# A change to a kernel

A Trainium2 kernel in raw Bass. Each change is traced through the code before it is run; then its result is given, and at the end why.

## The inputs

From the reference program:

~~~python
D_MODEL = 1024
BATCH = 1
SEQ = 512
DEPTH = 1
DEC_BATCH = 8
DEC_SEQ = 8
PAST_LEN = 1024
PAGE_SIZE = 128
C_CONV = 512
CONV_K = 31
N_HEADS = 8
N_KV = 2
HEAD_DIM = 64
HPG = N_HEADS // N_KV
CMP_BLOCK = 32
CMP_STRIDE = 16
CMP_RATIO = CMP_BLOCK // CMP_STRIDE
SEL_BLOCK = 64
N_SEL = 16
WINDOW = 512
Q_BLOCK = 128
ROPE_THETA = 10000.0
FORCE_BONUS = 1000.0
NEG_INF = -1e30
N_GROUPS = 4
EXP_PER_GROUP = 8
N_EXPERTS = N_GROUPS * EXP_PER_GROUP
TOP_K_IN_GROUP = 2
D_EXPERT = 128
EPS = 1e-6
KV_W = N_KV * HEAD_DIM
IN_SPLITS = (2 * C_CONV, N_HEADS * HEAD_DIM, KV_W, KV_W, KV_W, KV_W, KV_W, KV_W, 3 * N_HEADS, 2 * D_MODEL)
IN_COLS = sum(IN_SPLITS)
kernel_name = 'hybrid_conformer_nsa_hmoe_step'
~~~

The reference program's inputs, by name, type and shape:

~~~text
x_prompt: float32 [1, 512, 1024]
x_sample: float32 [8, 8, 1024]
cache_k_cmp: float32 [1, 80, 128, 2, 64]
cache_v_cmp: float32 [1, 80, 128, 2, 64]
cache_k_sel: float32 [1, 80, 128, 2, 64]
cache_v_sel: float32 [1, 80, 128, 2, 64]
state_k_win: float32 [1, 8, 512, 2, 64]
state_v_win: float32 [1, 8, 512, 2, 64]
state_conv: float32 [1, 8, 30, 512]
page_table: int32 [8, 8]
g_mix: float32 [1, 1024]
w_in: float32 [1, 1024, 4376]
w_dw: float32 [1, 31, 512]
b_dw: float32 [1, 512]
conv_norm_g: float32 [1, 512]
conv_norm_b: float32 [1, 512]
w_conv_out: float32 [1, 512, 1024]
w_ck1: float32 [1, 32, 64, 64]
b_ck1: float32 [1, 64]
w_ck2: float32 [1, 64, 64]
w_cv1: float32 [1, 32, 64, 64]
b_cv1: float32 [1, 64]
w_cv2: float32 [1, 64, 64]
w_nsa_out: float32 [1, 512, 1024]
w_o: float32 [1, 1024, 1024]
g_ffn: float32 [1, 1024]
w_rg: float32 [1, 1024, 4]
b_rg: float32 [1, 4]
w_re: float32 [1, 1024, 32]
b_re: float32 [1, 32]
w_gate: float32 [1, 32, 1024, 128]
w_up: float32 [1, 32, 1024, 128]
w_down: float32 [1, 32, 128, 1024]
g_final: float32 [1024]
~~~

## The kernel

This version passes the check below. Parts that the changes do not touch are left out, as marked.

~~~python
from contextlib import ExitStack
import numpy as np
import concourse.bass as bass
from concourse import mybir
F32 = mybir.dt.float32
BF16 = mybir.dt.bfloat16
I32 = mybir.dt.int32
U16 = mybir.dt.uint16
U32 = mybir.dt.uint32
ALU = mybir.AluOpType
ACT = mybir.ActivationFunctionType
AX = mybir.AxisListType
P = 128
D = 1024
KD = D // P
SEQ, DB, DS = 512, 8, 8
NS_TOK = DB * DS
T = SEQ + NS_TOK
NT = (T + P - 1) // P
# ... lines 20 to 22 left out
CC = C // P
# ... lines 24 to 26 left out
NKV = 2
# ... lines 28 to 39 left out
STR_S = DB * PAST // 16
STR_P = SEQ // 16
STR = STR_S + STR_P
NE = 32
NG = 4
EPG = 8
NR = NG + NE
F = 128
EPS = 1e-6
NEG = -1e30
U0, Q0, KV0, NG0, MG0, NCOL = 0, 1024, 1536, 2304, 2328, 4376
KVN = MG0 - KV0
# ... lines 52 to 72 left out
assert len(set(ORDER)) == len(ORDER)
JOB = {name: n for n, name in enumerate(ORDER)}
HOMES = {"sel": 0, "pt": 0, "small": 1, "pt2": 1, "imp": 1, "pcn": 2, "head": 2, "out": 3, "turn": 3}
PLACE, USED = [], [0] * SLOTS
for n, name in enumerate(ORDER):
# ... lines 78 to 85 left out
J_OUT = len(ORDER)
# ... lines 87 to 90 left out
LATE = [("wo", QT), ("wa", 0), ("n2", QT), ("wa", 1), ("lg", QT), ("wa", 2), ("wa", 3), ("wb", 0)]
for i in range(1, QT):
    LATE += [("wb", i), ("n2", i - 1), ("lg", i - 1)]
LATE += [("n2", QT - 1), ("lg", QT - 1)]
LATE_TILES = [QT, 0, 1, 2, 3]
JOB.update({name: J_OUT + 2 * KD + n for n, name in enumerate(LATE)})
J_POS = J_OUT + 2 * KD + len(LATE)
J_INV = J_POS + 1
J_MOE = J_INV + 1
BR = 64
# ... lines 101 to 109 stand in the diff
    o = a["outs"]
    with ExitStack() as ctx:
        def sem(name):
            return ctx.enter_context(nc.semaphore(name))
        def sb(name, shape, dt=F32):
            return ctx.enter_context(nc.sbuf_tensor(name, shape, dt))
        ps = ctx.enter_context(nc.psum_tensor("ps", [P, SLOTS, 1024], F32))
        def slot(j):
            return ps[:, home_of(j)[0], :]
        filled = [sem(f"filled{s}") for s in range(SLOTS)]
        emptied = [sem(f"emptied{s}") for s in range(SLOTS)]
        def count(j, it, per):
            return home_of(j)[1] if it is None else it * (per // SLOTS) + home_of(j)[1]
# ... lines 123 to 135 left out
        def take(eng, *jobs, it=None, per=0):
            highest(eng, filled, [want(j, it, per, 1) for j in jobs])
# ... lines 138 to 141 left out
        def give(ins, j):
            ins.then_inc(emptied[home_of(j)[0]], 1)
        PAIRS = DB // 2
        class Steps:
            def __init__(self, eng, s):
                self.eng, self.s, self.n, self.base = eng, s, 0, None
            def do(self, ins):
                self.n += 1
                ins.then_inc(self.s, 1)
                self.sync()
            def mark(self, ins):
                self.n += 1
                ins.then_inc(self.s, 1)
            def sync(self):
                v = self.n if self.base is None else self.base + self.n
                self.eng.wait_ge(self.s, v)
            def begin(self, it, per):
                self.per, self.n0 = per, self.n
                self.base = it * per
            def end(self, trips):
                assert self.n - self.n0 == self.per, (self.s, self.n - self.n0)
                self.n = self.n0 + self.per * trips
                self.base = None
# ... lines 165 to 167 left out
        keep1 = sb("keep1", [P, NT * KVN + NT * 2 * P])
        keep2 = sb("keep2", [P, CC * (PAD + SEQ) + CC * DB * (PAD + DS) + 2 * T])
        cv = sb("cv", [P, CC, T])
        oT = sb("oT", [P, HPG, T])
        keep3 = sb("keep3", [P, 4124])
        gates = sb("gates", [P, NT, 3 * NH])
        gS = sb("gS", [P, DB // 2, 3])
        ident = sb("ident", [P, P])
        identb = sb("identb", [P, P], BF16)
        causal = sb("causal", [P, P], BF16)
        cmask = sb("cmask", [P, QT, 32], BF16)
        rmask = sb("rmask", [P, 2, DS], BF16)
        ovl = sb("ovl", [HD, NSELB])
        jidx = sb("jidx", [P, NSELB])
        bonus = sb("bonus", [P, NSELB])
        anyok = sb("anyok", [P, 1])
        onesC = sb("onesC", [P, P])
        N_VEC = 2 * KD + 3 * CC
        vecs = sb("vecs", [P, N_VEC])
        gmix, gffn = vecs[:, 0:KD], vecs[:, KD:2 * KD]
        bdw, cng, cnb = (vecs[:, 2 * KD + n * CC:2 * KD + (n + 1) * CC] for n in range(3))
        gffn2 = sb("gffn2", [P, KD])
        b1 = sb("b1", [HD, 2])
        w2 = sb("w2", [HD, 2, HD])
        pidx = sb("pidx", [P, DB // 2 + 2 * DB], I32)
        gidx = sb("gidx", [P, DB // 2 + 2 * DB], I32)
        pmod = sb("pmod", [P, 4])
        ss = sb("ss", [P, 3, 8])
        rs = sb("rs", [P, 3, 8])
        mhalf = sb("mhalf", [P, 8])
# ... lines 198 to 204 stand in the diff
            base = arena[:, :] if base is None else base
            n = 1
            for x in shape:
                n *= x
            v = base[0:parts, at:at + n]
            if len(shape) == 2:
                v = v.rearrange("p (a b) -> p a b", b=shape[1])
            if len(shape) == 3:
                v = v.rearrange("p (a b c) -> p a b c", b=shape[1], c=shape[2])
            if len(shape) == 4:
                v = v.rearrange("p (a b c d) -> p a b c d", b=shape[1], c=shape[2], d=shape[3])
            return v
# ... lines 217 to 226 left out
        mg_flat = mgT[:, :, :].rearrange("p a b -> p (a b)")
# ... lines 228 to 284 left out
        wco = cut(0, CC, D, base=k1)
        wno = [cut(1024 * c, D, base=k2) for c in range(3)] + [cut(12700, D)]
        gfin = cut(3072, D, base=k2)
        mt = cut(11072, 2, T)
        wo = [cut(KD * 512 * n, KD, 512) for n in range(2)]
        xs2 = cut(0, NT, D, base=k1)
# ... lines 291 to 315 stand in the diff
        hid = [cut(13312 + P * s, P) for s in range(2)]
        hidT = [cut(13568 + P * s, P) for s in range(2)]
        got = [cut(0, NT, D, base=k1), cut(0, NT, D)]
        best_g, best = room(NT, 8), room(NT, 8)
        which_g, which = room(NT, 8).bitcast(U32), room(NT, 8).bitcast(U32)
        block_id, rows64 = room(NBLK), room(BR)
        token_hi, q_id = room(2 * NT), room(1)
        slot_at, block_no, row_no = room(2 * NT), room(2 * NT), room(2 * NT)
        slot_i, block_i = slot_at.bitcast(I32), block_no.bitcast(I32)
        found = room(5, NPAIR)
        xT_flat = xT[:, :, :].rearrange("p a b -> p (a b)")
        in_row = cut(0, NT * BR, base=cv_flat).bitcast(BF16).rearrange("p (x r) -> p x r", r=BR)
        in_block = cut(NT * BR, NT * NBLK, base=cv_flat).bitcast(BF16).rearrange("p (x b) -> p x b", b=NBLK)
        codes = cut(NT * (BR + NBLK), 2 * NT * NBLK, base=cv_flat).bitcast(BF16).rearrange("p (x c b) -> p x c b", c=2, b=NBLK)
# ... lines 330 to 343 stand in the diff
        s_const = sem("s_const")
        s_x = sem("s_x")
        s_x_tile = [sem(f"s_x_tile{i}") for i in range(NT)]
        s_wkv = [sem(f"s_wkv{n}") for n in range(KD // 2)]
# ... lines 348 to 413 left out
        s_we = [sem(f"s_we{s}") for s in range(HOMES_W)]
        s_wd = [sem(f"s_wd{s}") for s in range(HOMES_W)]
# ... lines 416 to 422 left out
        s_eid = sem("s_eid")
# ... lines 424 to 437 left out
        s_diag = sem("s_diag")
# ... lines 439 to 465 left out
        idx_loads = [(pidx[n * 64:(n + 1) * 64, r:r + 1], pt[2 * r + n, :].unsqueeze(1).to_broadcast([NPG, 8]).unsqueeze(2)) for n in range(2) for r in range(DB // 2)]
        quad_pt = pt.rearrange("b (h p) -> p (b h)", h=2)
        idx_loads += [(pidx[n * 32:(n + 1) * 32, DB // 2:], quad_pt[n:n + 1, :].to_broadcast([32, 2 * DB])) for n in range(4)]
        ALL_CONST = 16 * len(consts)
        firsts, at = [(ident[:, :], a["c_ident"])], 0
        for name in ("g_mix", "g_ffn", "b_dw", "conv_norm_g", "conv_norm_b"):
            n = KD if name.startswith("g_") else CC
            firsts.append((vec_rows[at:at + n, :], a[name].rearrange("l (k p) -> (l k) p", p=P)))
            at += n
        def more_blocks(eng):
            n = 2 * NUSUAL - NE
            return eng.value_load(eid[0:1, n:n + 1], min_val=0, max_val=NE)
        LAST_TILES = list(range(NT))
        FINALS = [0, 2, 1, 3, QT]
        ON_PE, SUMS = (1, 3), (0, 2, QT)
# ... lines 481 to 488 stand in the diff
        class Unit:
            def __init__(self, u):
                self.u = u
                self.c, self.qt, self.brs = units[u]
# ... lines 493 to 510 left out
        def _(sp):
# ... lines 512 to 594 left out
            take(sp, JOB["turn", PAIRS - 1])
            sp.wait_ge(s_scaled, 5 * PAIRS)
            sp.wait_ge(s_cn, CC)
            for i in range(QT):
# ... lines 599 to 612 stand in the diff
            sp.dma_start(gfin, a["g_final"].rearrange("(o n) -> o n", o=1).to_broadcast([P, D])).then_inc(s_gfin, 16)
            for x in range(2):
                gate_up(x)
                down(x)
            sp.wait_ge(s_merged, KD)
            with nc.allow_non_contiguous_dma(reason="a few columns"):
                sp.dma_start(wr[:, :, 0:NG], a["w_rg"][0].rearrange("(k p) n -> p k n", p=P)).then_inc(s_wr, 16)
            sp.dma_start(wr[:, :, NG:NR], a["w_re"][0].rearrange("(k p) n -> p k n", p=P)).then_inc(s_wr, 16)
            sp.dma_start(brow[:, 0:NG], a["b_rg"].to_broadcast([P, NG])).then_inc(s_wr, 16)
            sp.dma_start(brow[:, NG:NR], a["b_re"].to_broadcast([P, NE])).then_inc(s_wr, 16)
            sp.dma_start(tri, a["c_tri"]).then_inc(s_wr, 16)
            sp.dma_start(cidx, a["c_idx"].to_broadcast([P, N_CIDX])).then_inc(s_wr, 16)
            gate_up(2)
            down(2)
            down(3)
            for x in (9, 10):
                gate_up(x)
                down(x)
# ... lines 631 to 635 left out
            gate_up(3)
            gate_up(4)
# ... lines 638 to 640 left out
            down(4)
            gate_up(5)
            down(5)
            rows_kept(QT - 1)
            take(sp, JOB["lg", QT - 1])
            gate_up(6)
            down(6)
            down(7)
            sp.wait_ge(s_scat, 16 * NT)
            gate_up(7)
# ... lines 651 to 690 stand in the diff
            next_down(2 * NUSUAL - 2)
# ... lines 692 to 697 stand in the diff
                    gate_up(x, e)
                    freed(x, 3)
                    down(x, e)
            for s in range(2):
                sp.wait_ge(s_ye[s], 16 * ((NUSUAL + 1 - s) // 2))
# ... lines 703 to 707 left out
            for n, i in enumerate(FINALS[:-1]):
                sp.wait_ge(s_final, n + 1)
                sp.dma_start(o["y_prompt"][0, i * P:(i + 1) * P, :], h[:, i, :]).then_inc(s_out, 16)
            for n, c in enumerate(HALVES):
# ... lines 712 to 718 left out
        def on(t, i):
            return slice(0, TS[i])
# ... lines 721 to 742 left out
        def _(pool):
# ... lines 744 to 755 left out
            def rope(i):
# ... lines 757 to 761 left out
                for g in range(NKV):
# ... lines 763 to 770 left out
                    ins = nc.gpsimd.tensor_tensor(y[:, :, g, 1, :], t0, t1, ALU.add)
# ... lines 772 to 780 left out
            def strides(n, r):
                pool.indirect_dma_start(raw[r % 2].rearrange("p a b -> p (a b)"), None, strides_of[("cache_k_cmp", "cache_v_cmp")[n]],
                                        bass.IndirectOffsetOnAxis(ap=gidx[:, r:r + 1], axis=0)).then_inc(s_raw[r % 2], 16)
# ... lines 784 to 838 left out
            def gather(name, dst, b, s):
                for half in range(2):
                    n = DB // 2 + 2 * b + half
                    pool.indirect_dma_start(dst[:, half * 4:(half + 1) * 4, :].rearrange("p a b -> p (a b)"), None, quads_of[name],
                                            bass.IndirectOffsetOnAxis(ap=gidx[:, n:n + 1], axis=0)).then_inc(s, 16)
# ... lines 844 to 891 left out
            def rows_in(p):
                pool.indirect_dma_start(xe[p % 4], None, a["xscratch"][0:T, :], bass.IndirectOffsetOnAxis(ap=slots_of[:, 0, blocks_of(p):blocks_of(p) + 1], axis=0),
                                        bounds_check=T - 1, oob_is_err=False).then_inc(s_xe[p % 4], 16)
            def rows_out(p):
                result_of(pool, J_MOE + 4 * p + 2, J_MOE + 4 * p + 3)
                pool.indirect_dma_start(a["yscratch"][0:2 * T, :], bass.IndirectOffsetOnAxis(ap=slots_of[:, 1, blocks_of(p):blocks_of(p) + 1], axis=0), ye[p % 2], None,
                                        bounds_check=2 * T - 1, oob_is_err=False).then_inc(s_ye[p % 2], 16)
            def rows_of(p0, p1):
                for p in range(p0, min(p0 + 4, p1)):
                    if p >= 4:
                        take(pool, J_MOE + 4 * (p - 4))
                    rows_in(p)
                for p in range(p0, p1):
                    if p + 4 < p1:
                        take(pool, J_MOE + 4 * p)
# ... lines 907 to 913 stand in the diff
        @block.scalar
        def _(act):
            for dst, src in firsts:
                with nc.allow_non_contiguous_dma(reason="small vectors, once"):
# ... lines 918 to 983 left out
            def merge_gate(n, src):
                half = T // 2
# ... lines 986 to 1062 left out
            for c in range(CC):
                act.wait_ge(s_xc, c + 1)
                nc.scalar.activation(sq[:, c, :], cv[:, c, :], ACT.Square).then_inc(s_sqd, 1)
# ... lines 1066 to 1074 left out
            for c in range(CC):
                act.wait_ge(s_cn, c + 1)
                nc.scalar.activation(cv[:, c, :], cv[:, c, :], ACT.Silu, scale=cng[:, c:c + 1], bias=cnb[:, c:c + 1]).then_inc(s_silc, 1)
# ... lines 1078 to 1082 left out
            def turned_out(pair):
                j = JOB["turn", pair]
                take(act, j)
                at = SEQ + 2 * pair * DS
# ... lines 1087 to 1129 left out
            def activate(p):
                j = J_MOE + 4 * p
# ... lines 1132 to 1134 left out
                nc.scalar.activation(sil[p % 2], slot(j + 1)[:, 0:F], ACT.Silu).then_inc(s_sil, 1)
            def results(p):
                j = J_MOE + 4 * p
                if p >= 2:
                    act.wait_ge(s_ye[p % 2], 16 * (p // 2))
                for half in range(2):
                    take(act, j + 2 + half)
                    give(nc.scalar.activation(ye[p % 2][:, half * 512:(half + 1) * 512], slot(j + 2 + half)[:, 0:512], ACT.Copy), j + 2 + half)
            def experts(p0, p1):
                activate(p0)
                for p in range(p0, p1):
                    if p + 1 < p1:
# ... lines 1147 to 1153 stand in the diff
            with act.If(more < NE):
                experts(NUSUAL, NPAIR)
                for s in range(2):
                    act.wait_ge(s_ye[s], 16 * ((NPAIR + 1 - s) // 2))
            for i in LAST_TILES:
                act.dma_start(got[1][0:TS[i], i, :], a["yscratch"][T + i * P:T + i * P + TS[i], :]).then_inc(s_got[i], 16)
            for n, i in enumerate(FINALS):
                r = on(h, i)
                if i in ON_PE:
                    act.wait_ge(s_added, ON_PE.index(i) + 1)
                else:
                    act.wait_ge(s_hy, SUMS.index(i) + 1)
                nc.scalar.activation(got[0][r, i, :], summed(i) if i in ON_PE else h[r, i, :], ACT.Square, accum_out=ss[r, 2, i:i + 1]).then_inc(s_sq, 1)
                act.wait_ge(s_sq, 2 * NT + n + 1)
                nc.scalar.activation(rs[r, 2, i:i + 1], ss[r, 2, i:i + 1], ACT.Sqrt, scale=1.0 / D, bias=epsilon[r, 0:1]).then_inc(s_root, 1)
        @block.vector
        def _(dve):
            st = Steps(dve, s_dve)
# ... lines 1172 to 1179 left out
            def row_turned(i):
                j, n = JOB["norm", i], TS[i]
                take(dve, j)
                g = gmix.unsqueeze(2).to_broadcast([P, KD, n])
                give(V.tensor_tensor(xT[:, :, i * P:i * P + n], slot(j).rearrange("p (k c) -> p k c", c=P)[:, :, 0:n], g, ALU.mult), j)
            def keys_values(i):
# ... lines 1186 to 1189 left out
                else:
                    half = KVN // 2
# ... lines 1192 to 1207 left out
            def gated(c):
# ... lines 1209 to 1211 left out
                half = T // 2
# ... lines 1213 to 1219 left out
            def tap(c, k):
                if k == 0:
                    result_of(dve, JOB["ga", c])
                    V.tensor_scalar(cv[:, c, 0:SEQ], aP[:, c, 0:SEQ], wdw[:, c, 0:1], bdw[:, c:c + 1], ALU.mult, ALU.add).then_inc(s_tap[c], 1)
                else:
                    dve.wait_ge(s_tap[c], k)
                    V.scalar_tensor_tensor(cv[:, c, 0:SEQ], aP[:, c, k:k + SEQ], wdw[:, c, k:k + 1], cv[:, c, 0:SEQ], ALU.mult, ALU.add).then_inc(s_tap[c], 1)
# ... lines 1227 to 1237 left out
            def conv_sample(t0, t1):
# ... lines 1239 to 1243 left out
                for t in range(t0, t1):
# ... lines 1245 to 1248 left out
                    V.tensor_reduce(new[:, :, :, t], cprod, AX.X, ALU.add).then_inc(s_prod, 1)
                if t1 == DS:
                    dve.wait_ge(s_prod, 2 * DS)
                    for c in range(CC):
                        V.tensor_scalar(cv[:, c, SEQ:T], cv[:, c, SEQ:T], bdw[:, c:c + 1], None, ALU.add).then_inc(s_conv, 1)
            def compress_pre(n):
                dve.wait_ge(s_pads, 3)
                by_block = lambda x: x[:, 0:STR_S].rearrange("p (b n) -> p b n", b=DB)
# ... lines 1257 to 1276 left out
            for c in range(CC):
                at = (c // 2) * 512 + (c % 2) * 240
# ... lines 1279 to 1321 left out
            def maxima(u):
                x = unit[u]
                dve.wait_ge(s_score, u + 1)
                V.tensor_reduce(x.stat(0), x.by_branch(x.scores), AX.X, ALU.max, negate=True).then_inc(s_max, 1)
# ... lines 1326 to 1406 left out
            def selected_maxima(pair):
                j, x, v = JOB["sel", pair], imp[pair % 2], sv[pair % 2]
                take(dve, j)
                for hf in range(2):
                    sl = slot(j)[:, hf * 512:(hf + 1) * 512].rearrange("p (r b n) -> p r b n", r=4, n=16)
                    dropped = x[:, 4, hf * 8:(hf + 1) * 8].unsqueeze(1).unsqueeze(3).to_broadcast([P, 4, 8, 16])
                    ins = V.tensor_tensor(sl, sl, dropped, ALU.add)
# ... lines 1414 to 1427 left out
            def turned_out(pair):
                j = JOB["turn", pair]
                take(dve, j)
                at = SEQ + 2 * pair * DS
# ... lines 1432 to 1441 left out
            for c in range(CC):
                V.tensor_tensor(cv[:, c, :], cv[:, c, :], rstd, ALU.subtract).then_inc(s_xc, 1)
# ... lines 1444 to 1447 left out
            for c in range(CC):
                V.tensor_tensor(cv[:, c, :], cv[:, c, :], rstd, ALU.mult).then_inc(s_cn, 1)
# ... lines 1450 to 1499 left out
            def merged_out(half, i):
                j, c = JOB[("wa", "wb")[half], i], HALVES[half]
                take(dve, j)
                give(V.tensor_tensor(h[:, i, c], h[:, i, c], slot(j)[:, 0:512], ALU.add), j)
            def normed_turned(i):
                j, n = JOB["n2", i], TS[i]
                take(dve, j)
                g = gffn[:, :].unsqueeze(2).to_broadcast([P, KD, n])
                give(V.tensor_tensor(xT[:, :, i * P:i * P + n], slot(j).rearrange("p (k c) -> p k c", c=P)[:, :, 0:n], g, ALU.mult), j)
            def logits(i):
                j, r = JOB["lg", i], on(h, i)
# ... lines 1511 to 1513 left out
                V.scalar_tensor_tensor(lg[r, i, 0:NG], slot(j)[r, 0:NG], scale, brow[r, 0:NG], ALU.mult, ALU.add)
                give(V.scalar_tensor_tensor(lg[r, i, 8:], slot(j)[r, NG:NR], scale, brow[r, NG:NR], ALU.mult, ALU.add), j)
                result_of(dve, j)
            def counted(i):
                r, t = on(h, i), slice(i * NE, (i + 1) * NE)
                V.tensor_tensor(so_far[r, (i + 1) * NE:(i + 2) * NE], so_far[r, t], chosen[r, t], ALU.add).then_inc(s_chosen, 1)
            def choose(i):
                r, t = on(h, i), slice(i * NE, (i + 1) * NE)
                st.do(V.max(best_g[r, i, :], lg[r, i, 0:8]))
                st.do(V.max_index(which_g[r, i, :], best_g[r, i, :], lg[r, i, 0:8]))
                st.do(V.tensor_scalar(other_group[r, :], g_no[r, :], which_g[r, i, 0:1], NEG, ALU.not_equal, ALU.mult))
                st.do(V.tensor_tensor(in_group[r, :], lg[r, i, 8:], other_group[r, :], ALU.add))
                st.do(V.max(best[r, i, :], in_group[r, :]))
                st.do(V.max_index(which[r, i, :], best[r, i, :], in_group[r, :]))
                st.do(V.tensor_scalar(first[r, t], e_no[r, :], which[r, i, 0:1], None, ALU.is_equal))
                st.do(V.scalar_tensor_tensor(chosen[r, t], e_no[r, :], which[r, i, 1:2], first[r, t], ALU.is_equal, ALU.add))
                if 0 < i < QT:
# ... lines 1531 to 1545 stand in the diff
            e_row, blocks, limits = cidx[:, c0:c0 + NE], cidx[:, c0 + NE:c0 + NE + N_OVER], cidx[:, c0 + NE + N_OVER:N_CIDX]
            st.do(V.tensor_scalar(e_no, e_row, 1.0 / BR, None, ALU.mult))
# ... lines 1548 to 1553 stand in the diff
                V.tensor_scalar(rows64[:, n * NE:(n + 1) * NE], e_no, float(n * NE), None, ALU.add)
                V.tensor_scalar(token_hi[:, n * NT:(n + 1) * NT], blocks[:, 0:NT], float(P // 64), float(T // 64 * n), ALU.mult, ALU.add)
            V.tensor_scalar(tri_b, tri, float(C), None, ALU.mult)
            st.do(V.tensor_reduce(q_id, tri, AX.X, ALU.add))
            st.do(V.tensor_scalar(q_id, q_id, -float(C), float(P), ALU.mult, ALU.add))
# ... lines 1559 to 1574 left out
            counted(QT)
            def wide_at(x, w):
                return x.unsqueeze(2).to_broadcast([P, 2 * NT, w])
            by_tile = lambda x: x.rearrange("p (t e) -> p t e", e=NE)
            take(dve, J_POS)
# ... lines 1580 to 1593 stand in the diff
            st.sync()
            V.tensor_tensor(in_row, rows64.unsqueeze(1).to_broadcast([P, 2 * NT, BR]), wide_at(row_no, BR), ALU.is_equal)
            dve.wait_ge(s_onehot, 1)
            V.tensor_tensor(codes[:, :, 0, :], in_block, wide_at(token_hi, NBLK), ALU.mult).then_inc(s_onehot, 1)
            take(dve, J_INV)
            st.do(V.tensor_scalar(found[:, 0, :], slot(J_INV)[:, 0:NPAIR], 64.0, None, ALU.mult))
            give(V.tensor_tensor(found[:, 1, :], found[:, 0, :], slot(J_INV)[:, NPAIR:2 * NPAIR], ALU.add), J_INV)
            result_of(dve, J_INV)
            st.do(V.tensor_scalar(found[:, 2, :], found[:, 1, :], 0.0, NOWHERE, ALU.is_equal, ALU.mult))
            st.do(V.scalar_tensor_tensor(found[:, 3, :], found[:, 1, :], -1.0, found[:, 2, :], ALU.add, ALU.add))
            st.do(V.tensor_scalar(found[:, 4, :], found[:, 3, :], float(T), -float(T), ALU.is_ge, ALU.mult))
            V.tensor_tensor(slots_of[:, 0, :], found[:, 3, :], found[:, 4, :], ALU.add).then_inc(s_slots, 1)
# ... lines 1606 to 1616 stand in the diff
                V.tensor_scalar(pair_share, pair_exp, 1.0, None, ALU.add)
                st.do(V.reciprocal(group_share, group_share))
                st.do(V.reciprocal(pair_share, pair_share))
                V.tensor_tensor(mix[:, 0, :], group_share, pair_share, ALU.mult).then_inc(s_mix, 1)
                dve.wait_ge(s_mix, 1)
# ... lines 1622 to 1630 stand in the diff
                g = gffn2[:, :].unsqueeze(2).to_broadcast([P, KD, P])
                give(V.tensor_tensor(xeT[p % 2], slot(j).rearrange("p (k c) -> p k c", c=P), g, ALU.mult), j)
            def gate_up(p):
                j, s = J_MOE + 4 * p, p % 2
                take(dve, j + 1)
                dve.wait_ge(s_sil, p + 1)
                if p >= 2:
                    dve.wait_ge(s_hidT, p - 1)
                V.tensor_tensor(hid[s], slot(j + 1)[:, F:2 * F], sil[s], ALU.mult).then_inc(s_hid, 1)
                dve.wait_ge(s_hidT, p + 1)
                if p >= 2:
                    take(dve, j - 5)
                give(V.tensor_copy(hidT[s], slot(j + 1)[:, 512:512 + P]), j + 1)
# ... lines 1644 to 1657 stand in the diff
                i = FINALS[n]
                r = on(h, i)
                x = summed(i) if i in ON_PE else h[r, i, :]
                dve.wait_ge(s_root, n + 1)
                st.do(V.reciprocal(rs[r, 2, i:i + 1], rs[r, 2, i:i + 1]))
                for c in HALVES if n + 1 == NT else [slice(0, D)]:
                    V.scalar_tensor_tensor(h[r, i, c], x[:, c], rs[r, 2, i:i + 1], gfin[r, c], ALU.mult, ALU.mult).then_inc(s_final, 1)
            def rows_added(i):
                r = on(h, i)
                dve.wait_ge(s_got[i], 32)
                st.do(V.scalar_tensor_tensor(h[r, i, :], got[0][r, i, :], mix[r, 0, i:i + 1], h[r, i, :], ALU.mult, ALU.add))
                V.scalar_tensor_tensor(h[r, i, :], got[1][r, i, :], mix[r, 1, i:i + 1], h[r, i, :], ALU.mult, ALU.add).then_inc(s_hy, 1)
# ... lines 1670 to 1676 left out
        def _(pe):
# ... lines 1678 to 1695 left out
            def keys_values(i):
# ... lines 1697 to 1705 left out
                else:
                    half = KVN // 2
# ... lines 1708 to 1724 left out
            for c in range(CC):
                for half in range(2):
                    at = (c // 2) * 512 + (c % 2) * 240 + half * 120
# ... lines 1728 to 1852 left out
            def merge_gate(n, out, k0=0, k1=KD):
                half = T // 2
# ... lines 1855 to 1899 left out
            def cmp_scores(c):
                if c:
                    pe.wait_ge(s_cpt, c)
                for qt in range(QT):
                    at = cbank[:, qt * NKV * STR_P:(qt + 1) * NKV * STR_P]
# ... lines 1905 to 2141 left out
            busy(JOB["lg", QT - 1], 8)
            logits(QT - 1)
            busy(J_POS, 18)
            pe.wait_ge(s_chosen, QT)
            at = slot(J_POS)
            mm(at[:, 0:NT * NE], ones_b, so_far[:, 0:NT * NE], start=True, stop=False, skip_group_check=True)
            mm(at[:, 0:QT * NE], tri_b, chosen[:, 0:QT * NE], start=False, stop=True, skip_group_check=True)
            pe.wait_ge(s_chosen, NT)
            mm(at[:, QT * NE:NT * NE], tri_b[0:NS_TOK, :], chosen[0:NS_TOK, QT * NE:], start=False, stop=True, skip_group_check=True)
            fill(mm(at[:, 512:512 + NE], ones_b, so_far[:, NT * NE:], start=True, stop=True), J_POS)
            busy(J_INV, 42)
            pe.wait_ge(s_onehot, 3)
            for x in range(2 * NT):
                r = on(h, x % NT)
                for half in range(2):
                    last = mm(slot(J_INV)[half * BR:(half + 1) * BR, 0:2 * NPAIR].rearrange("p (c a) -> p c a", c=2), in_row[r, x, :],
                              codes[r, x, :, :].rearrange("p c (a b) -> p c a b", b=2)[:, :, :, half], start=x == 0, stop=x == 2 * NT - 1)
            fill(last, J_INV)
            def turn(p):
                j = J_MOE + 4 * p
                pe.wait_ge(s_xe[p % 4], 16 * (p // 4 + 1))
                claim(pe, j)
                for k in range(KD):
                    last = tr(slot(j)[:, k * P:(k + 1) * P], xe[p % 4].rearrange("c (p k) -> c p k", k=KD)[:, :, k], ident[:, :])
                fill(last, j)
            def gates_ups(p):
# ... lines 2168 to 2177 stand in the diff
                pe.wait_ge(s_hid, p + 1)
                tr(slot(J_MOE + 4 * p + 1)[:, 512:512 + P], hid[p % 2], ident[:, :]).then_inc(s_hidT, 1)
            def downs(p):
                j = J_MOE + 4 * p
                for half in range(2):
# ... lines 2183 to 2192 stand in the diff
                for p in (p0, p0 + 1):
                    turn(p)
                    if p == 0:
                        busy(J_MOE + 1, 16)
                for p in range(p0, p1):
                    gates_ups(p)
                    if p > p0:
                        downs(p - 1)
                    hidden(p)
                    if p + 2 < p1:
# ... lines 2203 to 2209 stand in the diff
            with pe.If(more < NE):
                experts(NUSUAL, NPAIR)
                last = J_MOE + 4 * (NPAIR - 1)
                result_of(pe, last, last + 1, last + 2, last + 3)
            for s in range(2):
                pe.wait_ge(s_ye[s], 16 * ((NUSUAL + 1 - s) // 2))
            for i in ON_PE:
                for c in HALVES:
                    mm(summed(i)[:, c], ident[:, :], h[:, i, c], start=True, stop=False, skip_group_check=True)
            pe.wait_ge(s_diag, 2 * len(ON_PE))
            for n, i in enumerate(ON_PE):
                pe.wait_ge(s_got[i], 32)
                for x in range(2):
                    for c in HALVES:
                        last = mm(summed(i)[:, c], diag[n][x], got[x][:, i, c], start=False, stop=x == 1, skip_group_check=True)
                last.then_inc(s_added, 1)
WEIGHTS = ("x_prompt x_sample cache_k_cmp cache_v_cmp cache_k_sel cache_v_sel state_k_win state_v_win state_conv page_table g_mix "
           "w_in w_dw b_dw conv_norm_g conv_norm_b w_conv_out w_ck1 b_ck1 w_ck2 w_cv1 b_cv1 w_cv2 w_nsa_out w_o g_ffn w_rg b_rg "
           "w_re b_re w_gate w_up w_down g_final").split()
KVP, KVS = (1, 1, SEQ, NKV, HD), (1, DB, DS, NKV, HD)
OUTS = [("y_prompt", (1, SEQ, D)), ("y_sample", (DB, DS, D)),
# ... lines 2231 to 2292 left out
~~~

## The check

Each version is built for the chip and then run in the instruction-level simulator with its race detector on. The run must end, and the outputs must be finite and agree with the reference within bounds. A version can fail by a data race, a semaphore race, a deadlock, NaN or inf, wrong values, a read of memory that it has not written, or a refusal by the build. The simulator fills memory that was never written with NaN and refuses most reads of bytes that still belong to an earlier tile.

## Change 1, to the kernel above

~~~diff
--- before.py
+++ after.py
@@ -101,9 +101,9 @@
 N_OVER = (2 * T - 1) // BR + 1
 NBLK = NE + N_OVER
 NPAIR = NBLK // 2
-NUSUAL = NE // 2 + 3
-MID = 8
-STEPS = list(range(MID)) + list(range(NE // 2, NUSUAL)) + list(range(MID, NE // 2))
+NUSUAL = NE // 2 + 2
+AHEAD = 11
+STEPS = list(range(7)) + [16, 7, 8, 9, 17] + list(range(10, 16))
 MAX_OVER = 2 * T // BR
 NOWHERE = 65536.0
 def build(nc, a):
@@ -198,7 +198,7 @@
         epsilon = sb("epsilon", [P, 1])
         slots_of = sb("slots_of", [P, 2, NPAIR], I32)
         mix = sb("mix", [P, 2, NT])
-        eid = sb("eid", [P, 2 * N_OVER], I32)
+        eid = sb("eid", [P, 2 * N_OVER + NE], I32)
         ARENA = 13900
         arena = sb("arena", [P, ARENA])
         def cut(at, *shape, parts=P, base=None):
@@ -291,25 +291,27 @@
         N_CIDX = NG + EPG + NE + N_OVER + MAX_OVER
         ROUTING = 6 * D
         xeT = [cut(ROUTING + 1024 * s, KD, P, base=mg_flat) for s in range(2)]
-        given = [ROUTING]
-        def room(*shape):
+        cv_flat = cv[:, :, :].rearrange("p a b -> p (a b)")
+        EARLY, KEPT_ROOM, BESIDE = [ROUTING, ROUTING + 2 * D, mg_flat], [ROUTING + 2 * D, 2 * KD * T, mg_flat], [NT * (BR + 3 * NBLK), CC * T, cv_flat]
+        def room(*shape, where=EARLY):
             n = 1
             for x in shape:
                 n *= x
-            given[0] += n
-            assert given[0] <= 2 * KD * T
-            return cut(given[0] - n, *shape, base=mg_flat)
+            where[0] += n
+            assert where[0] <= where[1]
+            return cut(where[0] - n, *shape, base=where[2])
         wr, lg = room(KD, NR), room(NT, 8 + NE)
-        brow, cidx, tri = room(NR), room(N_CIDX), room(P)
-        jump, at_place = room(NT * NE), room(NT * NE)
-        prod = room(2, NT * NE)
-        grid = cut(given[0] - 4 * NT * NE, N_OVER * NE, base=mg_flat)
-        firsts_seconds = room(2, NT * NE)
+        brow, cidx, tri = room(NR), room(N_CIDX, where=KEPT_ROOM), room(P)
+        expert_at = cut(BESIDE[0], NE - AHEAD, NE, base=cv_flat)
+        jump, at_place = room(NT * NE, where=BESIDE), room(NT * NE, where=BESIDE)
+        prod = room(2, NT * NE, where=BESIDE)
+        firsts_seconds = room(2, NT * NE, where=BESIDE)
         other_group, in_group = room(NE), room(NE)
         group_exp, pair_exp = room(NT, NG), room(NT)
         group_share, pair_share = room(NT), room(NT)
-        run, owners = room(NE + 1), room(N_OVER)
-        cv_flat = cv[:, :, :].rearrange("p a b -> p (a b)")
+        run, kept_run = room(NE + 1, where=KEPT_ROOM), room(NE + 1, where=KEPT_ROOM)
+        owners, missing, resident = (room(N_OVER, where=KEPT_ROOM) for n in range(3))
+        owner, ended = (room(N_OVER // 2, NE, where=KEPT_ROOM) for n in range(2))
         ye = [cut(1024 * s, D, base=cv_flat) for s in range(2)]
         sil = [cut(2048 + P * s, P, base=cv_flat) for s in range(2)]
         xe = [cut(1024 * s, D, base=k2) for s in range(3)] + [cut(0, D, base=oT_flat)]
@@ -330,14 +332,25 @@
         tri_b, ones_b = (room(P // 2).bitcast(BF16) for n in range(2))
         chosen = room(NT * NE // 2).bitcast(BF16)
         so_far = room((NT + 1) * NE // 2).bitcast(BF16)
-        e_no, g_no, one_e, over_at = (room(NE) for n in range(4))
-        n_over = room(NE).bitcast(I32)
-        row_at, shift = room(2 * NT), room(NE)
+        e_no, n_over_words, shift, place64 = (room(NE, where=KEPT_ROOM) for n in range(4))
+        n_over = n_over_words.bitcast(I32)
+        g_no, one_e, over_at, kept, may_keep, late64, must_move, other_shift, moved = (room(NE) for n in range(9))
+        def blocks_of(p):
+            return STEPS[p] if p < NUSUAL else p
         WU = D
         diag = [[cut(2048 + P * x, P, base=oT_flat) for x in range(2)], [cut(4096 + P * x, P, base=k2) for x in range(2)]]
         gu_homes = [(k3, 0), (k3, 2), (None, 10), (None, 0), (None, 2), (None, 5), (xT_flat, 0), (k1, 0), (k1, 2), (mg_flat, 0), (mg_flat, 2)]
         dn_homes = [(None, 8), (None, 9), (None, 12), (oT_flat, 1), (None, 4), (None, 7), (xT_flat, 2), (xT_flat, 3), (k1, 4), (mg_flat, 4), (mg_flat, 5)]
         HOMES_W = len(gu_homes)
+        assert HOMES_W == AHEAD
+        KEPT = 2 * NUSUAL - NE
+        def block_of(x):
+            return 2 * blocks_of(x // 2) + x % 2
+        def home_w(x):
+            over = block_of(x) - NE
+            return (block_of(x) if over < 0 else AHEAD + over if x < 2 * NUSUAL else x) % HOMES_W
+        def in_home(x):
+            return [y for y in range(x) if home_w(y) == home_w(x)]
         wgu = [cut(WU * n, 2, KD, P, base=b) for b, n in gu_homes]
         wdn = [cut(WU * n, D, base=b) for b, n in dn_homes]
         s_first = sem("s_first")
@@ -481,8 +494,6 @@
         HALVES = [slice(0, D // 2), slice(D // 2, D)]
         def summed(i):
             return ps[:, ON_PE.index(i), :]
-        def blocks_of(p):
-            return STEPS[p] if p < NUSUAL else p
         units = [(c, qt, brs) for c in range(HPG) for qt, brs in ((0, (0, 1)), (1, (0, 1)), (2, (0,)), (2, (1,)), (3, (0,)), (3, (1,)))]
         NU = len(units)
         PER_C = NU // HPG
@@ -599,14 +610,13 @@
                 sp.dma_start(h[:, i, :], a["x_prompt"][0, i * P:(i + 1) * P, :]).then_inc(s_x, 16)
             sp.dma_start(h[0:NS_TOK, QT, :], a["x_sample"].rearrange("b t d -> (b t) d")).then_inc(s_x, 16)
             def expert_of(x):
-                e = 2 * blocks_of(x // 2) + x % 2
-                return slice(e, e + 1)
+                return slice(x, x + 1)
             def gate_up(x, e=None):
                 for n, name in enumerate(("w_gate", "w_up")):
-                    sp.dma_start(wgu[x % HOMES_W][:, n:n + 1, :, :].rearrange("p e k f -> p e (k f)"),
-                                 a[name][0, expert_of(x) if e is None else e].rearrange("e (p k) f -> p e (k f)", p=P)).then_inc(s_we[x % HOMES_W], 16)
+                    sp.dma_start(wgu[home_w(x)][:, n:n + 1, :, :].rearrange("p e k f -> p e (k f)"),
+                                 a[name][0, expert_of(x) if e is None else e].rearrange("e (p k) f -> p e (k f)", p=P)).then_inc(s_we[home_w(x)], 16)
             def down(x, e=None):
-                sp.dma_start(wdn[x % HOMES_W].unsqueeze(1), a["w_down"][0, expert_of(x) if e is None else e].rearrange("e f n -> f e n")).then_inc(s_wd[x % HOMES_W], 16)
+                sp.dma_start(wdn[home_w(x)].unsqueeze(1), a["w_down"][0, expert_of(x) if e is None else e].rearrange("e f n -> f e n")).then_inc(s_wd[home_w(x)], 16)
             take(sp, J_OUT - 1)
             for n, c in enumerate(HALVES):
                 sp.dma_start(wo[n], a["w_o"][0].rearrange("(k p) n -> p k n", p=P)[:, :, c]).then_inc(s_wo, 16)
@@ -651,40 +661,40 @@
             gate_up(8)
             down(8)
             def over(x):
-                n = x // 2
-                n = 2 * (blocks_of(n) - NE // 2) + x % 2
+                n = block_of(x) - NE
                 used = sp.value_load(eid[0:1, n:n + 1], min_val=0, max_val=NE)
                 at = sp.value_load(eid[0:1, N_OVER + n:N_OVER + n + 1], min_val=0, max_val=NE - 1)
                 return used, bass.ds(at, 1)
+            def placed(x):
+                at = sp.value_load(eid[0:1, 2 * N_OVER + x:2 * N_OVER + x + 1], min_val=0, max_val=NE - 1)
+                return None, bass.ds(at, 1)
             def freed(x, what):
-                take(sp, J_MOE + 4 * ((x - HOMES_W) // 2) + what)
-            more_of = {}
+                take(sp, J_MOE + 4 * (in_home(x)[-1] // 2) + what)
+            asked = {}
             def next_gate_up(x):
-                if blocks_of(x // 2) < NE // 2:
-                    freed(x, 1)
-                    gate_up(x)
+                asked[x] = used, e = over(x) if block_of(x) >= NE else placed(block_of(x))
+                freed(x, 1)
+                if used is None:
+                    gate_up(x, e)
                     return
-                more_of[x] = used, e = over(x)
-                freed(x, 1)
                 sp.nop(nofuse=True)
                 with sp.If(used < NE):
                     gate_up(x, e)
                 with sp.Else():
-                    sp.sem_inc(s_we[x % HOMES_W], 32)
+                    sp.sem_inc(s_we[home_w(x)], 32)
             def next_down(x):
+                used, e = asked[x]
                 freed(x, 3)
-                if x not in more_of:
-                    down(x)
+                if used is None:
+                    down(x, e)
                     return
-                used, e = more_of[x]
                 sp.nop(nofuse=True)
                 with sp.If(used < NE):
                     down(x, e)
                 with sp.Else():
-                    sp.sem_inc(s_wd[x % HOMES_W], 16)
+                    sp.sem_inc(s_wd[home_w(x)], 16)
+            sp.wait_ge(s_eid, 3)
             for x in range(HOMES_W, 2 * NUSUAL):
-                if x == 2 * MID:
-                    sp.wait_ge(s_eid, 2)
                 next_gate_up(x)
                 if x - 2 >= HOMES_W:
                     next_down(x - 2)
@@ -692,6 +702,7 @@
             next_down(2 * NUSUAL - 1)
             more = more_blocks(sp)
             with sp.If(more < NE):
+                sp.wait_ge(s_eid, 4)
                 for x in range(2 * NUSUAL, 2 * NPAIR):
                     _, e = over(x)
                     freed(x, 1)
@@ -907,7 +918,7 @@
                         rows_in(p + 4)
                     rows_out(p)
             rows_of(0, NUSUAL)
-            pool.wait_ge(s_eid, 2)
+            pool.wait_ge(s_eid, 3)
             more = more_blocks(pool)
             with pool.If(more < NE):
                 rows_of(NUSUAL, NPAIR)
@@ -1147,7 +1158,7 @@
                         activate(p + 1)
                     results(p)
             experts(0, NUSUAL)
-            act.wait_ge(s_eid, 2)
+            act.wait_ge(s_eid, 3)
             more = more_blocks(act)
             for s in range(2):
                 act.wait_ge(s_ye[s], 16 * ((NUSUAL + 1 - s) // 2))
@@ -1531,15 +1542,15 @@
                     counted(i)
                 if i == 0:
                     V.tensor_copy(so_far[:, NE:2 * NE], chosen[:, 0:NE]).then_inc(s_chosen, 1)
-                V.tensor_scalar(second[r, t], e_no[r, :], which[r, i, 1:2], None, ALU.is_equal)
-                st.do(V.tensor_scalar(row_at.rearrange("p (n t) -> p n t", n=2)[r, :, i], which[r, i, 0:2], float(BR), None, ALU.mult))
+                st.do(V.tensor_scalar(second[r, t], e_no[r, :], which[r, i, 1:2], None, ALU.is_equal))
                 if i == QT - 1:
                     st.do(V.tensor_copy(so_far[NS_TOK:, NT * NE:], so_far[NS_TOK:, QT * NE:NT * NE]))
             V.memset(epsilon[:, :], EPS)
             samples_merged_out()
             first, second = firsts_seconds[:, 0, :], firsts_seconds[:, 1, :]
-            for t, x in ((lg[:, :, 0:NG], 0.0), (lg[:, :, NG:8], NEG), (best, 0.0), (best_g, 0.0), (firsts_seconds, 0.0), (so_far[:, 0:NE], 0.0), (row_at, 0.0), (one_e, 1.0), (ones_b, 1.0)):
+            for t, x in ((lg[:, :, 0:NG], 0.0), (lg[:, :, NG:8], NEG), (best, 0.0), (best_g, 0.0), (firsts_seconds, 0.0), (so_far[:, 0:NE], 0.0), (may_keep[:, 0:HOMES_W], 0.0), (may_keep[:, HOMES_W:], 1.0), (must_move[:, 0:HOMES_W], float(BR)), (must_move[:, HOMES_W:], 0.0), (one_e, 1.0), (ones_b, 1.0)):
                 V.memset(t, x)
+            V.memset(kept_run, 0.0)
             st.do(V.memset(run, 0.0))
             dve.wait_ge(s_wr, 16 * 6)
             c0 = NG + EPG
@@ -1548,6 +1559,7 @@
             for g in range(NG):
                 V.memset(g_no[:, g * EPG:(g + 1) * EPG], float(g))
             V.tensor_scalar(over_at, e_row, -1.0, float(BR * (NE - 1)), ALU.mult, ALU.add)
+            V.tensor_scalar(late64, may_keep, float(BR), None, ALU.mult)
             V.tensor_copy(block_id[:, 0:NE], e_no)
             V.tensor_scalar(block_id[:, NE:NBLK], blocks, float(NE), None, ALU.add)
             for n in range(2):
@@ -1580,14 +1592,25 @@
             at, total = slot(J_POS)[:, 0:NT * NE], slot(J_POS)[:, 512:512 + NE]
             st.do(V.tensor_scalar(n_over, total, -1.0, 0.0, ALU.add, ALU.max))
             st.do(V.tensor_scalar(n_over, n_over, 6, None, ALU.arith_shift_right))
+            st.mark(V.scalar_tensor_tensor(kept, n_over, 1.0, may_keep, ALU.is_equal, ALU.mult))
             st.do(V.tensor_tensor_scan(run[:, 1:], one_e, n_over, 0.0, ALU.mult, ALU.add))
-            st.do(V.scalar_tensor_tensor(shift, run[:, 0:NE], float(BR), over_at, ALU.mult, ALU.add))
-            st.do(V.scalar_tensor_tensor(by_tile(jump), by_tile(at), float(BR), shift.unsqueeze(1).to_broadcast([P, NT, NE]), ALU.is_ge, ALU.mult))
-            give(V.tensor_tensor(at_place, jump, at, ALU.add), J_POS)
+            st.mark(V.tensor_tensor_scan(kept_run[:, 1:], one_e, kept, 0.0, ALU.mult, ALU.add))
+            st.do(V.scalar_tensor_tensor(other_shift, run[:, 0:NE], float(BR), over_at, ALU.mult, ALU.add))
+            st.mark(V.scalar_tensor_tensor(place64, kept_run[:, 0:NE], -float(BR), e_row, ALU.mult, ALU.add))
+            st.do(V.scalar_tensor_tensor(other_shift, must_move, kept_run[:, NE:NE + 1], other_shift, ALU.mult, ALU.add))
+            st.mark(V.scalar_tensor_tensor(place64, late64, kept_run[:, NE:NE + 1], place64, ALU.mult, ALU.add))
+            st.do(V.scalar_tensor_tensor(shift, other_shift, -float(BR * (NE - 1 - AHEAD)), kept, ALU.add, ALU.mult))
+            st.mark(V.scalar_tensor_tensor(moved, kept_run[:, 0:NE], float(BR), place64, ALU.mult, ALU.subtract))
+            st.do(V.tensor_tensor(shift, other_shift, shift, ALU.subtract))
+            st.do(V.scalar_tensor_tensor(moved, moved, float(BR * AHEAD), kept, ALU.add, ALU.mult))
+            st.do(V.tensor_tensor(place64, place64, moved, ALU.add))
+            st.do(V.tensor_tensor(by_tile(at_place), by_tile(at), place64.unsqueeze(1).to_broadcast([P, NT, NE]), ALU.add))
+            give(V.scalar_tensor_tensor(by_tile(jump), by_tile(at), float(BR), shift.unsqueeze(1).to_broadcast([P, NT, NE]), ALU.is_ge, ALU.mult), J_POS)
             result_of(dve, J_POS)
+            st.do(V.tensor_tensor(at_place, jump, at_place, ALU.add))
             st.do(V.tensor_tensor(prod, firsts_seconds, at_place.unsqueeze(1).to_broadcast([P, 2, NT * NE]), ALU.mult))
             st.do(V.tensor_reduce(row_no, prod.rearrange("p c (t e) -> p (c t) e", e=NE), AX.X, ALU.add))
-            st.do(V.tensor_tensor(slot_i, row_no, row_at, ALU.add))
+            st.do(V.tensor_copy(slot_i, row_no))
             st.do(V.tensor_scalar(block_i, slot_i, 6, None, ALU.arith_shift_right))
             st.mark(V.scalar_tensor_tensor(row_no, block_i, -float(BR), slot_i, ALU.mult, ALU.add))
             V.tensor_tensor(in_block, block_id.unsqueeze(1).to_broadcast([P, 2 * NT, NBLK]), wide_at(block_i, NBLK), ALU.is_equal).then_inc(s_onehot, 1)
@@ -1606,11 +1629,30 @@
             V.tensor_copy(slots_of[:, 1, :], found[:, 3, :]).then_inc(s_slots, 1)
             V.tensor_tensor(group_exp, lg[:, :, 0:NG], best_g[:, :, 0:1].to_broadcast([P, NT, NG]), ALU.subtract).then_inc(s_sub, 1)
             V.tensor_tensor(pair_exp, best[:, :, 1], best[:, :, 0], ALU.subtract).then_inc(s_sub, 1)
-            owner = grid.rearrange("p (n w) -> p n w", w=NE)
-            st.do(V.tensor_tensor(owner, run[:, 1:].unsqueeze(1).to_broadcast([P, N_OVER, NE]), blocks.unsqueeze(2).to_broadcast([P, N_OVER, NE]), ALU.is_le))
-            st.do(V.tensor_reduce(owners, owner, AX.X, ALU.add))
-            V.tensor_copy(eid[:, 0:N_OVER], owners).then_inc(s_eid, 1)
-            V.tensor_scalar(eid[:, N_OVER:], owners, float(NE - 1), None, ALU.min).then_inc(s_eid, 1)
+            late = NE - HOMES_W
+            st.do(V.tensor_tensor(expert_at, place64.unsqueeze(1).to_broadcast([P, late, NE]), e_row[:, HOMES_W:].unsqueeze(2).to_broadcast([P, late, NE]), ALU.is_equal))
+            st.do(V.tensor_tensor(expert_at, expert_at, e_no.unsqueeze(1).to_broadcast([P, late, NE]), ALU.mult))
+            st.do(V.tensor_reduce(moved[:, 0:late], expert_at, AX.X, ALU.add))
+            V.tensor_copy(eid[:, 2 * N_OVER + HOMES_W:], moved[:, 0:late]).then_inc(s_eid, 1)
+            def owners_of_blocks(n0, n1):
+                n, by_block = slice(n0, n1), lambda x: x.unsqueeze(1).to_broadcast([P, n1 - n0, NE])
+                number = blocks[:, n].unsqueeze(2).to_broadcast([P, n1 - n0, NE])
+                who, done = owner[:, 0:n1 - n0, :], ended[:, 0:n1 - n0, :]
+                st.mark(V.tensor_tensor(who, by_block(place64), number, ALU.is_le))
+                st.do(V.tensor_tensor(done, by_block(shift), number, ALU.is_le))
+                st.do(V.tensor_tensor(who, who, done, ALU.subtract))
+                st.do(V.tensor_tensor(who, who, by_block(e_no), ALU.mult))
+                st.do(V.tensor_reduce(owners[:, n], who, AX.X, ALU.add))
+                return V.tensor_copy(eid[:, N_OVER + n0:N_OVER + n1], owners[:, n])
+            st.mark(V.tensor_tensor(place64, shift, place64, ALU.add))
+            st.mark(V.tensor_scalar(missing, blocks, run[:, NE:NE + 1], float(NE), ALU.is_ge, ALU.mult))
+            st.do(V.tensor_scalar(resident[:, 0:KEPT], blocks[:, 0:KEPT], kept_run[:, NE:NE + 1], float(NE), ALU.is_lt, ALU.mult))
+            st.mark(V.tensor_scalar(place64, place64, 1.0 / BR, -float(NE - 1), ALU.mult, ALU.add))
+            st.do(V.tensor_tensor(missing[:, 0:KEPT], missing[:, 0:KEPT], resident[:, 0:KEPT], ALU.add))
+            st.mark(V.tensor_tensor(shift, place64, n_over, ALU.add))
+            V.tensor_copy(eid[:, 0:N_OVER], missing).then_inc(s_eid, 1)
+            st.sync()
+            owners_of_blocks(0, KEPT).then_inc(s_eid, 1)
             def weights():
                 dve.wait_ge(s_ex, 2)
                 st.do(V.tensor_reduce(group_share, group_exp, AX.X, ALU.add))
@@ -1622,9 +1664,6 @@
                 V.tensor_tensor(mix[:, 1, :], mix[:, 0, :], pair_exp, ALU.mult).then_inc(s_mix, 1)
                 dve.wait_ge(s_mix, 2)
             weights()
-            for n, i in enumerate(ON_PE):
-                V.tensor_scalar(diag[n][0], ident[:, :], mix[:, 0, i:i + 1], None, ALU.mult).then_inc(s_diag, 1)
-                V.tensor_scalar(diag[n][1], ident[:, :], mix[:, 1, i:i + 1], None, ALU.mult).then_inc(s_diag, 1)
             def put_rows(p):
                 j = J_MOE + 4 * p
                 take(dve, *([j, j - 7] if p >= 2 else [j]))
@@ -1644,14 +1683,21 @@
             def experts(p0, p1):
                 for p in (p0, p0 + 1):
                     put_rows(p)
+                if p0 == 0:
+                    for n, i in enumerate(ON_PE):
+                        V.tensor_scalar(diag[n][0], ident[:, :], mix[:, 0, i:i + 1], None, ALU.mult).then_inc(s_diag, 1)
+                        V.tensor_scalar(diag[n][1], ident[:, :], mix[:, 1, i:i + 1], None, ALU.mult).then_inc(s_diag, 1)
                 for p in range(p0, p1):
                     gate_up(p)
                     if p + 2 < p1:
                         put_rows(p + 2)
             experts(0, NUSUAL)
-            dve.wait_ge(s_eid, 2)
+            dve.wait_ge(s_eid, 3)
             more = more_blocks(dve)
             with dve.If(more < NE):
+                half = (N_OVER + KEPT) // 2
+                owners_of_blocks(KEPT, half)
+                owners_of_blocks(half, N_OVER).then_inc(s_eid, 1)
                 experts(NUSUAL, NPAIR)
             dve.wait_ge(s_gfin, 16)
             def final(n):
@@ -2168,10 +2214,10 @@
                 j = J_MOE + 4 * p
                 claim(pe, j + 1, after=(j,))
                 for x in (2 * p, 2 * p + 1):
-                    pe.wait_ge(s_we[x % HOMES_W], 32 * (x // HOMES_W + 1))
+                    pe.wait_ge(s_we[home_w(x)], 32 * (len(in_home(x)) + 1))
                 for k in range(KD):
                     for u in range(2):
-                        last = mm(slot(j + 1)[u * BR:(u + 1) * BR, 0:2 * F], xeT[p % 2][:, k, u * BR:(u + 1) * BR], wgu[(2 * p + u) % HOMES_W][:, :, k, :],
+                        last = mm(slot(j + 1)[u * BR:(u + 1) * BR, 0:2 * F], xeT[p % 2][:, k, u * BR:(u + 1) * BR], wgu[home_w(2 * p + u)][:, :, k, :],
                                   start=k == 0, stop=k == KD - 1)
                 fill(last, j + 1)
             def hidden(p):
@@ -2183,10 +2229,10 @@
                     claim(pe, j + 2 + half, after=(j + 1,) if half == 0 else ())
                     if half == 0:
                         for x in (2 * p, 2 * p + 1):
-                            pe.wait_ge(s_wd[x % HOMES_W], 16 * (x // HOMES_W + 1))
+                            pe.wait_ge(s_wd[home_w(x)], 16 * (len(in_home(x)) + 1))
                     for u in range(2):
                         last = mm(slot(j + 2 + half)[u * BR:(u + 1) * BR, 0:512], hidT[p % 2][:, u * BR:(u + 1) * BR],
-                                  wdn[(2 * p + u) % HOMES_W][:, half * 512:(half + 1) * 512], start=True, stop=True)
+                                  wdn[home_w(2 * p + u)][:, half * 512:(half + 1) * 512], start=True, stop=True)
                     fill(last, j + 2 + half)
             busy(J_MOE, 66)
             def experts(p0, p1):
@@ -2203,7 +2249,7 @@
                         turn(p + 2)
                 downs(p1 - 1)
             experts(0, NUSUAL)
-            pe.wait_ge(s_eid, 2)
+            pe.wait_ge(s_eid, 3)
             more = more_blocks(pe)
             last = J_MOE + 4 * (NUSUAL - 1)
             result_of(pe, last, last + 1, last + 2, last + 3)
~~~

### Trace

1. The diff in order.
- NUSUAL 19→18, with AHEAD=11 and a new STEPS.
- `eid` grows to 68 words.
- `room` is split into EARLY (mg_flat 6144–8192), KEPT_ROOM (8192–9216) and BESIDE (cv_flat 1070–2304).
- New names `kept`, `may_keep`, `place64` and others. `home_w`/`in_home` replace `x % HOMES_W`.
- SP: `placed`, `asked`, `s_eid` waits of 3 and 4.
- Pool, ACT, PE: `s_eid` 2→3, homes from `home_w`.
- DVE: memsets, placement arithmetic, `expert_at`, `owners_of_blocks`, diag moved, and two `owners_of_blocks` calls inside `dve.If`.

2. Sizes. N_OVER=1151//64+1=18, NBLK=50, NPAIR=25, KEPT=36-32=4. EARLY: 288+200+36+128+64+25+10+80+80+114+11+30+125+128+80+96+288=1783 of 2048. KEPT_ROOM: 80+66+54+576+128=904 of 1024. BESIDE: 1070+160+160+320+320=2030, below 2304. `expert_at` takes 21·32=672 words, to 1742. The asserts hold. `eid` grows by 128 bytes.

3. Does anything in EARLY live past `put_rows`, whose xeT covers 6144–8192? The in-branch `owners_of_blocks` reads `place64`, `shift`, `e_no`, `blocks`, `owner`, `ended` and `owners`, all in KEPT_ROOM. The moved diag reads `ident` and `mix`, both separate tensors. Nothing live is overwritten.

4. Is cv dead when `firsts_seconds` (1710–2030) is cleared? The clear follows `samples_merged_out()`, whose w_o products need the merged convolution output. The listed later users are in_row/in_block/codes (ending at 1070), ye (0–2048) and sil (from 2048). `expert_at` reuses jump, at_place, prod and the head of firsts_seconds after `row_no` is reduced under `st.do`. ACT writes ye[1] only after results fed by DVE's later `put_rows`. The printed order separates them.

5. Homes. x=14,15 are blocks 32,33 in homes 0,1; the previous users are x=11,12. x=22,23 are blocks 34,35 in homes 2,3; the previous users are x=13 (block 13) and x=16 (block 14). So overflow block n follows block 11+n directly, and skipping its load leaves the right weights. x=26 follows 14 and x=28 follows 22. PE waits `32 * (len(in_home(x)) + 1)`: x=14 needs 96, from x=0, x=11, and a load or `sem_inc(…, 32)`.

6. Can SP's waits cycle with PE? x=15's gate load waits for gates of p=6, which need x=12,13 and downs(4). Those weights are already issued. x=23 waits for p=8, which comes after downs(6); downs up to x=20 have been issued by then. x=28 waits for p=11, after downs(9). There is no cycle here.

7. Placement. Non-kept late expert: place e+K-kr, shift run+31-e, so offset 64 lands in block 32+K+run-kr. Early expert: `must_move` adds K, giving 32+K+run. Kept expert: place 11+rank, shift 20, giving 32+rank. All are distinct. `expert_at` inverts place64 into `eid[36+11+j]`. `shift+place64` over 64 minus 31 is the first overflow block, and adding `n_over` gives the end; owners follow. Values stay small integers, exact in fp32.

8. Are the new dependent operands ordered? Each `st.mark` is followed by an `st.do` or an `st.sync()` before its result is used: `kept_run` is marked before the `other_shift` step whose wait covers it, and the second `place64` is covered by the `shift` step. Before `owners_of_blocks(0, KEPT)` there is `st.sync()`. `jump` is covered by `result_of(dve, J_POS)`. `s_eid` reaches 3 through three DVE increments in one stream; every reader outside the branch uses entries written by then.

9. The branch: `with dve.If(more < NE): … owners_of_blocks(KEPT, half); owners_of_blocks(half, N_OVER).then_inc(s_eid, 1)`. Each call makes one `st.mark` and four `st.do`: five increments of `s_dve`, each adding one to Python's `self.n`. Two calls add 10. Python runs the body while building, whether or not the chip takes the branch. What does the code after it expect?

10. `Steps.sync` waits for `self.n` when `base` is None, and nothing printed near here calls `begin`/`end`. Before the change the branch held only `experts(NUSUAL, NPAIR)`; its printed helpers `put_rows` and `gate_up` use own semaphores, not `st`. After the branch, `final` runs `st.do(V.reciprocal(...))` and `rows_added` runs `st.do(...)`. With N steps before the branch, the first such step waits for N+11. If the branch is skipped, `s_dve` stands at N+1 and nothing else printed raises it. The shown text goes straight from the branch body to `dve.wait_ge(s_gfin, 16)`, with no Else making up the 10.

11. Is the branch skipped? `more` reads eid[0,4], which is `missing[4]`: 32 when the total of overflow blocks is at most 4, else 0. 1152 assignments over 32 experts average 36, below 64, and the schedule names 18 pairs usual, so a total of at most 4 is the expected case. The data is not printed, so this remains a strong likelihood. If the branch is taken, the counts agree, `s_eid` 4 is met for SP, and the homes for x≥36 follow `in_home`.

12. Forecast. Placement, homes, rooms and `s_eid` ordering close. The fault met is the conditional increments of `s_dve`: with the branch skipped, VectorE waits ten short in the final sums, `s_final` is never raised, and SP waits with it. A hang is the forecast, the only escape being inputs with more than four overflow blocks.

Verdict before the run: it deadlocks (chance of passing: 14 in 100).

### Result

The version deadlocked.

~~~text
DeadlockException: Deadlock detected!
simulate(): machine quiescent with 29 timeline(s) still parked — deadlock:
  core 0 I-1222: parked on SemWait { wait: SyncWait { sync_type: semaphore, id: 244, ant_name: Some("s_final"), wait_mode: sem_ge_imm, wait_value: Some(1), wait_reg: None }, receive_overhead_ns: 0 }
  core 0 I-2652: parked on SemWait { wait: SyncWait { sync_type: semaphore, id: 251, ant_name: Some("s_hy"), wait_mode: sem_ge_imm, wait_value: Some(1), wait_reg: None }, receive_overhead_ns: 8 }
  core 0 I-4330: parked on SemWait { wait: SyncWait { sync_type: semaphore, id: 127, ant_name: Some("s_dve"), wait_mode: sem_ge_imm, wait_value: Some(224), wait_reg: None }, receive_overhead_ns: 7 }
[cut]
~~~

## Trying a fix

Steps 9 to 11 found this fault. VectorE is parked on `s_dve` at 224, which is N+11 with N=213: the skipped branch leaves the ten increments of its two `owners_of_blocks` calls unmade. The waits for 1 on `s_hy` and `s_final` follow from it; the message is cut.

~~~diff
--- before.py
+++ after.py
@@ -1695,4 +1695,5 @@
             dve.wait_ge(s_eid, 3)
             more = more_blocks(dve)
+            steps_before = st.n
             with dve.If(more < NE):
                 half = (N_OVER + KEPT) // 2
@@ -1700,4 +1701,6 @@
                 owners_of_blocks(half, N_OVER).then_inc(s_eid, 1)
                 experts(NUSUAL, NPAIR)
+            with dve.Else():
+                dve.sem_inc(s_dve, st.n - steps_before)
             dve.wait_ge(s_gfin, 16)
             def final(n):
~~~

The Else raises `s_dve` by the ten counts that the branch would have made, so both paths reach the same total before the final sums. VectorE has already waited for all its earlier steps, so the bulk increment races with none. The form copies SP's `Else` with `sem_inc`. What remains is a fault in placement, weights or the final sums that the hang hid; the trace's arithmetic speaks against one. Chance of passing: 85 in 100.

The patched version passed the check.

The pass confirms that, with the branch skipped, the missing ten increments were what held VectorE, and that the `Else` supplies them; nothing ran on a chip. The patch cures the fault and gives up no overlap and no part of the change. The branch taken was not tested.

## Why change 1 failed

The rule, that a count kept at build time must match the increments made on both paths of a runtime branch where a later wait uses that count, comes from the code: Python runs the branch body and steps `st.n` whichever way the chip goes.

Before the change the branch held only `experts(NUSUAL, NPAIR)`, whose printed helpers do not step `st`, so skipping it cost no count. A chip would hang too: the Trainium skill's page on debugging hangs lists unsatisfiable semaphore waits as a cause.

The trace in hindsight. The forecast of a deadlock was right. Steps 9 and 10 decided it, and step 11's guess about the data is supported by the deadlock and by the pass once the skipped path was supplied. Step 10 speaks only for the printed lines when it says that nothing else raises `s_dve`, and the parked wait bears it out for the rest; step 4's order of earlier users of `cv` leans partly on left-out lines. The patched version keeps the placement, homes and rooms that steps 2 to 8 closed, so its pass supports those for the path it ran. The remark in step 11 on the taken branch is not run. No second fault showed.

To carry over. When instructions move into a runtime `If`, check whether they step a counter kept by Python at build time, and compare the semaphore's value on the skipped path with the first wait after the branch.
